# Longer plain head for the first feed-forward block, SiLU condition rows kept in DRAM, and re-paced modulation and fill work

A Trainium2 kernel in Tile, reviewed for correctness before it was run.

## The reference

~~~python
import math
import jax, jax.numpy as jnp
from jax import lax
import numpy as np
D_MODEL = 1024
BATCH = 1
SEQ = 128
DEPTH = 2
DEC_BATCH = 1
DEC_SEQ = 512
PAST_LEN = 128
GRID_W = 64
POS_BASE = 10000.0
EPS = 1e-6
N_MOD = 9
D_FF = 2816
N_HEADS_A = 16
HEAD_DIM_A = 64
D_INNER_A = N_HEADS_A * HEAD_DIM_A
N_GROUPS_A = 2
D_STATE = 128
CONV_A = 5
SSD_CHUNK = 128
D_XBC = D_INNER_A + 2 * N_GROUPS_A * D_STATE
POOL_WINDOWS = (2, 4, 8, 16)
N_POOL_GROUPS = len(POOL_WINDOWS)
POOL_GROUP_DIM = 128
D_POOL = N_POOL_GROUPS * POOL_GROUP_DIM
D_IN_EVEN = D_INNER_A + D_XBC + 2 * N_HEADS_A + D_POOL
D_OUT_EVEN = D_INNER_A + D_POOL
N_HEADS_C = 8
MLP_CHUNK = 128
D_C = 1024
HEAD_DIM_C = D_C // N_HEADS_C
D_D = 1024
CONV_D = 31
D_IN_ODD = 2 * D_C + 2 * D_D
D_OUT_ODD = D_C + D_D
N_EVEN = (DEPTH + 1) // 2
N_ODD = DEPTH // 2
kernel_name = 'hybrid_ssd_pool_gmlp_conformer_diffusion_step'
def rms_norm(x, g):
    xf = x.astype(jnp.float32)
    y = xf * lax.rsqrt(jnp.mean(xf * xf, axis=-1, keepdims=True) + EPS)
    return (y * g.astype(jnp.float32)).astype(x.dtype)
def layer_norm(x, g, b):
    xf = x.astype(jnp.float32)
    xc = xf - jnp.mean(xf, axis=-1, keepdims=True)
    y = xc * lax.rsqrt(jnp.mean(xc * xc, axis=-1, keepdims=True) + EPS)
    return (y * g.astype(jnp.float32) + b.astype(jnp.float32)).astype(x.dtype)
def modulate(h, shift, scale):
    return h * (1.0 + scale[:, None, :]) + shift[:, None, :]
def swiglu(h, w_gate, w_up, w_down):
    return (jax.nn.silu(h @ w_gate) * (h @ w_up)) @ w_down
def depthwise_conv_centred(x, w, b):
    k = w.shape[0]
    y = lax.conv_general_dilated(x, w.astype(x.dtype)[:, None, :], window_strides=(1,),
                                 padding=[(k // 2, k // 2)],
                                 dimension_numbers=('NWC', 'WIO', 'NWC'),
                                 feature_group_count=x.shape[-1])
    return y + b
def grid_position_code(n_tokens, dtype):
    rows = n_tokens // GRID_W
    quarter = D_MODEL // 4
    freqs = jnp.exp(-math.log(POS_BASE) * jnp.arange(quarter, dtype=jnp.float32) / quarter)
    row = jnp.broadcast_to(jnp.arange(rows, dtype=jnp.float32)[:, None], (rows, GRID_W)).reshape(-1)
    col = jnp.broadcast_to(jnp.arange(GRID_W, dtype=jnp.float32)[None, :], (rows, GRID_W)).reshape(-1)
    ang_r = row[:, None] * freqs
    ang_c = col[:, None] * freqs
    return jnp.concatenate([jnp.sin(ang_r), jnp.cos(ang_r), jnp.sin(ang_c), jnp.cos(ang_c)],
                           axis=-1).astype(dtype)
def ssd_chunked(x, dt, a_neg, bmat, cmat, h0):
    b, L, H, P = x.shape
    G, N = bmat.shape[2], bmat.shape[3]
    E = H // G
    Q = SSD_CHUNK
    nc = L // Q
    f32 = jnp.float32
    dt = dt.astype(f32)
    xd = (x.astype(f32) * dt[..., None]).reshape(b, nc, Q, G, E, P)
    a_cs = jnp.cumsum((dt * a_neg).reshape(b, nc, Q, G, E), axis=2)
    bm = bmat.astype(f32).reshape(b, nc, Q, G, N)
    cm = cmat.astype(f32).reshape(b, nc, Q, G, N)
    seg = a_cs[:, :, :, None] - a_cs[:, :, None, :]
    lower = jnp.tril(jnp.ones((Q, Q), dtype=bool))[None, None, :, :, None, None]
    lmat = jnp.exp(jnp.where(lower, seg, -jnp.inf))
    scores = jnp.einsum('bclgn,bcsgn->bclsg', cm, bm)
    y_diag = jnp.einsum('bclsge,bcsgep->bclgep', scores[..., None] * lmat, xd)
    decay_to_end = jnp.exp(a_cs[:, :, -1:] - a_cs)
    states = jnp.einsum('bcsgn,bcsgep->bcgepn', bm, xd * decay_to_end[..., None])
    chunk_decay = jnp.exp(a_cs[:, :, -1])
    def step(h, inp):
        dec, st = inp
        return h * dec[..., None, None] + st, h
    h_last, h_prev = lax.scan(step, h0.astype(f32).reshape(b, G, E, P, N),
                              (jnp.moveaxis(chunk_decay, 1, 0), jnp.moveaxis(states, 1, 0)))
    h_prev = jnp.moveaxis(h_prev, 0, 1)
    y_off = jnp.einsum('bclgn,bcgepn->bclgep', cm, h_prev) * jnp.exp(a_cs)[..., None]
    y = (y_diag + y_off).reshape(b, L, H, P)
    return y, h_last.reshape(b, H, P, N)
def multiscale_pool(u, pool_w, pool_scale):
    b, L, _ = u.shape
    ug = u.astype(jnp.float32).reshape(b, L, N_POOL_GROUPS, POOL_GROUP_DIM)
    cs = jnp.concatenate([jnp.zeros((b, 1, N_POOL_GROUPS, POOL_GROUP_DIM), jnp.float32),
                          jnp.cumsum(ug, axis=1)], axis=1)
    t = jnp.arange(L)
    outs = []
    for gi, win in enumerate(POOL_WINDOWS):
        lo = jnp.clip(t - win // 2, 0, L)
        hi = jnp.clip(t - win // 2 + win, 0, L)
        cs_g = cs[:, :, gi]
        mean = (cs_g[:, hi] - cs_g[:, lo]) / (hi - lo).astype(jnp.float32)[None, :, None]
        outs.append(mean - ug[:, :, gi])
    pooled = jnp.stack(outs, axis=2)
    mixed = jnp.einsum('blgc,gcd->blgd', pooled, pool_w.astype(jnp.float32)).reshape(b, L, D_POOL)
    return (mixed * pool_scale.astype(jnp.float32)).astype(u.dtype)
def ssd_pool_mixer(h, h0, w_in, conv_w, conv_b, dt_bias, a_log, d_skip, ssd_norm_g,
                   pool_w, pool_scale, w_out):
    b, L, _ = h.shape
    z, xbc, dt_raw, pool_in = jnp.split(
        h @ w_in, [D_INNER_A, D_INNER_A + D_XBC, D_INNER_A + D_XBC + 2 * N_HEADS_A], axis=-1)
    xbc = jax.nn.silu(depthwise_conv_centred(xbc, conv_w, conv_b))
    xs, bm, cm = jnp.split(xbc, [D_INNER_A, D_INNER_A + N_GROUPS_A * D_STATE], axis=-1)
    xs = xs.reshape(b, L, N_HEADS_A, HEAD_DIM_A)
    bm = bm.reshape(b, L, N_GROUPS_A, D_STATE)
    cm = cm.reshape(b, L, N_GROUPS_A, D_STATE)
    dt = jax.nn.softplus(dt_raw.reshape(b, L, 2, N_HEADS_A).astype(jnp.float32)
                         + dt_bias.astype(jnp.float32))
    a_neg = -jnp.exp(a_log.astype(jnp.float32))
    y_f, hf = ssd_chunked(xs, dt[:, :, 0], a_neg[0], bm, cm, h0[:, 0])
    flip = lambda t: jnp.flip(t, axis=1)
    y_b, hb = ssd_chunked(flip(xs), flip(dt[:, :, 1]), a_neg[1], flip(bm), flip(cm), h0[:, 1])
    y = (y_f + flip(y_b)).astype(h.dtype) + d_skip[:, None] * xs
    y_a = rms_norm(y.reshape(b, L, D_INNER_A) * jax.nn.silu(z), ssd_norm_g)
    y_p = multiscale_pool(pool_in, pool_w, pool_scale)
    out = jnp.concatenate([y_a, y_p], axis=-1) @ w_out
    return out, jnp.stack([hf, hb], axis=1)
def gmlp_conv_mixer(h, w_in, v_ln_g, v_ln_b, sp_w, sp_b, dw_w, dw_b, cn_g, cn_b, w_out):
    b, L, _ = h.shape
    u, v, ga, gg = jnp.split(h @ w_in, [D_C, 2 * D_C, 2 * D_C + D_D], axis=-1)
    u = jax.nn.gelu(u)
    v = layer_norm(jax.nn.gelu(v), v_ln_g, v_ln_b)
    vc = v.reshape(b, L // MLP_CHUNK, MLP_CHUNK, N_HEADS_C, HEAD_DIM_C)
    sv = jnp.einsum('hts,bcshd->bcthd', sp_w, vc) + sp_b.T[None, None, :, :, None]
    y_c = u * sv.reshape(b, L, D_C)
    glu = ga * jax.nn.sigmoid(gg)
    y_d = jax.nn.silu(layer_norm(depthwise_conv_centred(glu, dw_w, dw_b), cn_g, cn_b))
    return jnp.concatenate([y_c, y_d], axis=-1) @ w_out
def setup_inputs(seed: int = 0) -> dict:
    key = jax.random.key(seed)
    k = jax.random.split(key, 32)
    f32 = jnp.float32
    def nrm(i, shape, scale=1.0):
        return jax.random.normal(k[i], shape, f32) * scale
    def near_one(i, shape):
        return 1.0 + 0.02 * jax.random.normal(k[i], shape, f32)
    dt0 = jnp.exp(jax.random.uniform(k[14], (N_EVEN, 2, N_HEADS_A), f32,
                                     math.log(1e-3), math.log(1e-1)))
    return {
        'x_prompt': nrm(0, (BATCH, SEQ, D_MODEL)),
        'x_sample': nrm(1, (DEC_BATCH, DEC_SEQ, D_MODEL)),
        'c': nrm(2, (DEC_BATCH, D_MODEL)),
        'state_ssd': nrm(3, (DEC_BATCH, N_EVEN, 2, N_HEADS_A, HEAD_DIM_A, D_STATE), 0.5),
        'c_ctx': nrm(4, (D_MODEL,)),
        'w_mod': nrm(5, (DEPTH, D_MODEL, N_MOD * D_MODEL), 0.5 * D_MODEL ** -0.5),
        'b_mod': nrm(6, (DEPTH, N_MOD * D_MODEL), 0.02),
        'norm_g': near_one(7, (DEPTH, 3, D_MODEL)),
        'ffn_w_gate': nrm(8, (DEPTH, 2, D_MODEL, D_FF), D_MODEL ** -0.5),
        'ffn_w_up': nrm(9, (DEPTH, 2, D_MODEL, D_FF), D_MODEL ** -0.5),
        'ffn_w_down': nrm(10, (DEPTH, 2, D_FF, D_MODEL), D_FF ** -0.5),
        'ev_w_in': nrm(11, (N_EVEN, D_MODEL, D_IN_EVEN), D_MODEL ** -0.5),
        'ev_conv_w': nrm(12, (N_EVEN, CONV_A, D_XBC), CONV_A ** -0.5),
        'ev_conv_b': nrm(13, (N_EVEN, D_XBC), 0.02),
        'ev_dt_bias': dt0 + jnp.log(-jnp.expm1(-dt0)),
        'ev_a_log': jnp.log(jax.random.uniform(k[15], (N_EVEN, 2, N_HEADS_A), f32, 1.0, 16.0)),
        'ev_d_skip': near_one(16, (N_EVEN, N_HEADS_A)),
        'ev_ssd_norm_g': near_one(17, (N_EVEN, D_INNER_A)),
        'ev_pool_w': nrm(18, (N_EVEN, N_POOL_GROUPS, POOL_GROUP_DIM, POOL_GROUP_DIM), POOL_GROUP_DIM ** -0.5),
        'ev_pool_scale': near_one(19, (N_EVEN, D_POOL)),
        'ev_w_out': nrm(20, (N_EVEN, D_OUT_EVEN, D_MODEL), D_OUT_EVEN ** -0.5),
        'od_w_in': nrm(21, (N_ODD, D_MODEL, D_IN_ODD), D_MODEL ** -0.5),
        'od_v_ln_g': near_one(22, (N_ODD, D_C)),
        'od_v_ln_b': nrm(23, (N_ODD, D_C), 0.02),
        'od_sp_w': nrm(24, (N_ODD, N_HEADS_C, MLP_CHUNK, MLP_CHUNK), MLP_CHUNK ** -0.5),
        'od_sp_b': near_one(25, (N_ODD, N_HEADS_C, MLP_CHUNK)),
        'od_dw_w': nrm(26, (N_ODD, CONV_D, D_D), CONV_D ** -0.5),
        'od_dw_b': nrm(27, (N_ODD, D_D), 0.02),
        'od_cn_g': near_one(28, (N_ODD, D_D)),
        'od_cn_b': nrm(29, (N_ODD, D_D), 0.02),
        'od_w_out': nrm(30, (N_ODD, D_OUT_ODD, D_MODEL), D_OUT_ODD ** -0.5),
        'final_norm_g': near_one(31, (D_MODEL,)),
    }
def reference(x_prompt, x_sample, c, state_ssd, c_ctx, w_mod, b_mod, norm_g,
              ffn_w_gate, ffn_w_up, ffn_w_down, ev_w_in, ev_conv_w, ev_conv_b,
              ev_dt_bias, ev_a_log, ev_d_skip, ev_ssd_norm_g, ev_pool_w, ev_pool_scale,
              ev_w_out, od_w_in, od_v_ln_g, od_v_ln_b, od_sp_w, od_sp_b, od_dw_w, od_dw_b,
              od_cn_g, od_cn_b, od_w_out, final_norm_g):
    def trunk(x, cond, ssd_init):
        sc = jax.nn.silu(cond)
        finals = []
        for i in range(DEPTH):
            m = (sc @ w_mod[i] + b_mod[i]).reshape(cond.shape[0], N_MOD, D_MODEL)
            hn = modulate(rms_norm(x, norm_g[i, 0]), m[:, 0], m[:, 1])
            x = x + 0.5 * m[:, 2][:, None] * swiglu(hn, ffn_w_gate[i, 0], ffn_w_up[i, 0], ffn_w_down[i, 0])
            hn = modulate(rms_norm(x, norm_g[i, 1]), m[:, 3], m[:, 4])
            j = i // 2
            if i % 2 == 0:
                mix, fin = ssd_pool_mixer(hn, ssd_init[:, j], ev_w_in[j], ev_conv_w[j], ev_conv_b[j],
                                          ev_dt_bias[j], ev_a_log[j], ev_d_skip[j], ev_ssd_norm_g[j],
                                          ev_pool_w[j], ev_pool_scale[j], ev_w_out[j])
                finals.append(fin)
            else:
                mix = gmlp_conv_mixer(hn, od_w_in[j], od_v_ln_g[j], od_v_ln_b[j], od_sp_w[j], od_sp_b[j],
                                      od_dw_w[j], od_dw_b[j], od_cn_g[j], od_cn_b[j], od_w_out[j])
            x = x + m[:, 5][:, None] * mix
            hn = modulate(rms_norm(x, norm_g[i, 2]), m[:, 6], m[:, 7])
            x = x + 0.5 * m[:, 8][:, None] * swiglu(hn, ffn_w_gate[i, 1], ffn_w_up[i, 1], ffn_w_down[i, 1])
        return rms_norm(x, final_norm_g), jnp.stack(finals, axis=1)
    b_ctx = x_prompt.shape[0]
    zero_state = jnp.zeros((b_ctx, N_EVEN, 2, N_HEADS_A, HEAD_DIM_A, D_STATE), x_prompt.dtype)
    y_prompt, ctx_states = trunk(x_prompt, c_ctx[None, :], zero_state)
    new_state_ssd = ctx_states.astype(x_prompt.dtype)
    x_lat = x_sample + grid_position_code(x_sample.shape[1], x_sample.dtype)[None]
    y_sample, _ = trunk(x_lat, c, state_ssd)
    return (y_prompt, y_sample, new_state_ssd)
_first_inputs = setup_inputs
def setup_inputs(seed=0):
    import zlib
    import numpy as np
    out = dict(_first_inputs(seed))
    spreads = {}
    factors = {'ev_d_skip': 8.0,
     'ev_ssd_norm_g': 8.0,
     'ev_pool_scale': 8.0,
     'od_v_ln_g': 8.0,
     'od_v_ln_b': 8.0,
     'od_sp_b': 8.0,
     'od_dw_b': 8.0,
     'od_cn_g': 8.0,
     'od_cn_b': 8.0,
     'final_norm_g': 2.903}
    for name, (base, spread) in spreads.items():
        noise = np.random.default_rng([zlib.crc32(name.encode()), seed]).standard_normal(out[name].shape)
        drawn = base * np.exp(spread * noise) if base else spread * noise
        out[name] = __import__('jax').numpy.asarray(drawn.astype(out[name].dtype))
    for name, factor in factors.items():
        out[name] = (out[name] * factor).astype(out[name].dtype)
    return out
_narrow_inputs = setup_inputs
def setup_inputs(seed=0):
    out = dict(_narrow_inputs(seed))
    wider = {'ev_d_skip': 4.21,
     'ev_ssd_norm_g': 3.93,
     'ev_pool_scale': 6.19,
     'od_v_ln_g': 8.68,
     'od_v_ln_b': 8.7,
     'od_sp_b': 8.84,
     'od_cn_g': 8.06,
     'od_cn_b': 9.04,
     'final_norm_g': 3.28}
    for name, times in wider.items():
        mean = out[name].mean()
        out[name] = (mean + times * (out[name] - mean)).astype(out[name].dtype)
    return out
_drawn_inputs = setup_inputs
def setup_inputs(seed=0):
    import zlib
    import numpy as np
    out = dict(_drawn_inputs(seed))
    spreads = {}
    factors = {}
    for name, (base, spread) in spreads.items():
        noise = np.random.default_rng([zlib.crc32(name.encode()), seed]).standard_normal(out[name].shape)
        drawn = base * np.exp(spread * noise) if base else spread * noise
        out[name] = __import__('jax').numpy.asarray(drawn.astype(out[name].dtype))
    for name, factor in factors.items():
        out[name] = (out[name] * factor).astype(out[name].dtype)
    return out
~~~

## The kernel before

This version passed the check below.

Parts that the change does not touch are left out, as marked.

~~~python
from contextlib import ExitStack
import numpy as np
import concourse.bass as bass
import concourse.bacc as bacc
import concourse.tile as tile
from concourse import mybir
from concourse.bass_utils import run_bass_kernel_spmd
F32 = mybir.dt.float32
F32R = mybir.dt.float32r
AF = mybir.ActivationFunctionType
ALU = mybir.AluOpType
PSUM = bass.MemoryType.PSUM
P = 128
D = 1024
KC = 8
T = 640
TH = 320
NP_TOK = 128
NCH = 5
DFF = 2816
NJ = 22
DEPTH = 2
NMOD = 9
NH = 16
EPS = 1e-6
WB = 9
RB = 4
NSTD = 3
TAP_EARLY = 400
NORM_EARLY = 200
PE_TAPS = 16
RW = 655 + PE_TAPS - 4
REPS = 1
OB = 21
XW_EARLY = 600
CONV_LATE = 3000
CONV_AT = (1, 2, 3, 4, 5, 7, 9, 11)
SV_LAG = 2
LN_STEPS = ((0, 'sum', 0), (0, 'sum', 1), (0, 'mean', 0), (0, 'mean', 1), (3, 'sq', 0), (5, 'sq', 1), (7, 'var', 1), (11, 'var', 0))
Y_AT = (1, 3)
XS0 = 2
ACT_TAP = (6, 12)
DT_EARLY = 100
SIDE = ((-2, 'dt'), (3, 'b'), (5, 'cum'), (6, 'sc'))
PRE = (2, 1)
FILL_SEQ = ('x2', 'x3', 'z0', 'x4', 'z1', 'p0', 'z2', 'x5', 'z3', 'x6', 'z4', 'x7', 'z5', 'p1', 'z6', 'p2', 'z7', 'p3')
FILLS = ((2, 0, 3), (2, 1, 1), (3, 0, 1), (3, 0, 1), (2, 1, 2), (2, 0, 2), (1, 1, 1), (2, 0, 4))
EI_SEQ = tuple(range(4 + XS0)) + tuple(dict(x=4, z=12, p=20)[n[0]] + int(n[1]) for n in FILL_SEQ)
GRID_W = 64
GROUPS = ((0, 6), (6, 11), (11, 16), (16, 22))
POOL_WINDOWS = (2, 4, 8, 16)
CONV_A = 5
CONV_D = 31
A, B = 0, 1
SL = (slice(0, TH), slice(TH, T))
SEGS = (((0, 128, 1), (128, 320, 0)), ((320, 640, 0),))
CV = {}
_o = 0
# ... lines 59 to 63 left out
NCV = _o
def build(tc, ap):
    nc = tc.nc
    V, S, TE, G = nc.vector, nc.scalar, nc.tensor, nc.gpsimd
    ctx = ExitStack()
    with ctx:
        ctx.enter_context(tc.manual_schedule(engines={mybir.EngineType.PE}))
        cpool = ctx.enter_context(tc.tile_pool(name="consts", bufs=1))
        wpool = ctx.enter_context(tc.tile_pool(name="weights", bufs=1))
        xpool = ctx.enter_context(tc.tile_pool(name="xres", bufs=KC))
        spool = ctx.enter_context(tc.tile_pool(name="slabs", bufs=8))
        tpool = ctx.enter_context(tc.tile_pool(name="temps", bufs=10))
        pspool = ctx.enter_context(tc.tile_pool(name="psum", bufs=8, space=PSUM))
        state = {"pool": None, "ctx": None}
        uid = [0]
        def nm(p):
            uid[0] += 1
            return f"{p}_{uid[0]}"
        def slab(dt=F32, cols=T):
            return state["pool"].tile([P, cols], dt, tag="s", name=nm("slab"))
        def pair():
            return spool.tile([P, 2, T], F32R, tag="s", name=nm("pair"))
        def quad():
            return spool.tile([P, 4, TH], F32R, tag="s", name=nm("quad"))
        class Rows:
            def __init__(self):
# ... lines 90 to 105 left out
        def open_phase(bufs):
            state["ctx"] = ExitStack()
            state["pool"] = state["ctx"].enter_context(tc.tile_pool(name=nm("phase"), bufs=bufs, reuse_waits="tile"))
        def close_phase():
            if state["ctx"] is not None:
                state["ctx"].close()
                while yclose:
                    yclose.pop().close()
                state["ctx"] = None
        def tmp(cols=TH, dt=F32):
            return tpool.tile([P, cols], dt, tag="t", name=nm("tmp"))
        def psum(cols=512):
            return pspool.tile([P, cols], F32, tag="ps", name=nm("ps"))
        cv = cpool.tile([P, NCV], F32, name="cv")
        cst = cpool.tile([P, 3, P], F32, name="cst")
        ident, tri_le, tri_ge = cst[:, 0, :], cst[:, 1, :], cst[:, 2, :]
        ones_d = cpool.tile([P, P], F32, name="ones_d")
        ones_1 = cpool.tile([P, P], F32, name="ones_1")
        dummy = cpool.tile([P, 1], F32, name="dummy")
        eps_t = cpool.tile([P, 1], F32, name="eps_t")
        mod = cpool.tile([P, DEPTH, NMOD, KC, 2], F32, name="mod")
# ... lines 127 to 129 left out
        def cvc(name, i):
            o = CV[name] + i
            return cv[:, o:o + 1]
        units = {}
        plan = []
        def add_unit(key, src, n, m):
            units[key] = (src, n, m)
            plan.append(key)
        for L in range(DEPTH):
            def ffn_units(f):
                for gi, (j0, j1) in enumerate(GROUPS):
                    for j in range(j0, j1):
                        if j < NSTD:
                            add_unit(("g", L, f, j), ap["wg"][L, f, j], 8, 128)
                            add_unit(("u", L, f, j), ap["wu"][L, f, j], 8, 128)
                        else:
                            add_unit(("s", L, f, j), ap["wgu"][L, f, j - NSTD], 8, 128)
                    for m in range(8):
                        add_unit(("d", L, f, gi, m), ap["wd"][L, f, m, :, j0 * P:j1 * P], j1 - j0, 128)
            ffn_units(0)
            if L == 0:
                add_unit(("ei", "dt"), ap["wdt"], 8, 32)
                for j in EI_SEQ:
                    add_unit(("ei", j), ap["wei"][j], 8, 128)
                for m in range(8):
                    add_unit(("eop", m), ap["weo"][m, :, 8 * P:12 * P], 4, 128)
                for m in range(8):
                    add_unit(("eoa", m), ap["weo"][m, :, 0:8 * P], 8, 128)
            else:
                for j in range(8):
                    add_unit(("oga", j), ap["woi"][8 + j], 8, 128)
# ... lines 161 to 171 left out
        loaded = {}
        wpos = [0]
        LOOK = 2
        def raw_tile(src, n, m):
            raw = wpool.tile([P, n, m], F32, tag="raw", name=nm("wr"), bufs=RB)
# ... lines 177 to 180 left out
        def w_split(src, n, m, **kw):
            pool = kw.pop("pool", wpool)
            hi = pool.tile([P, n, m], F32R, name=nm("wh"), **kw)
            lo = pool.tile([P, n, m], F32R, name=nm("wl"), **kw)
# ... lines 185 to 189 left out
        def sums_load(key):
            src, n, m = units[key]
            ph = state["pool"]
            s31 = ph.tile([P, 8, m], F32, tag="s31", name=nm("ws"), bufs=2)
# ... lines 194 to 199 left out
            loaded[key] = dict(P1=half(x1, 1), P2=half(x1, 0), s31=s31, g=g)
        def sums_split(key):
            src, n, m = units[key]
            ph, l = state["pool"], loaded[key]
            s31, g = l.pop("s31"), l.pop("g")
            u1 = raw_tile(src[:, 12 * m:16 * m], 4, m)
            x2 = w_split(s31, 8, m, tag="w", bufs=WB)
            V.tensor_add(s31[:, 0:4, :], g[:, 4:8, :], s31[:, 4:8, :])
            V.tensor_add(s31[:, 4:8, :], g[:, 0:4, :], s31[:, 0:4, :])
            x3 = w_split(s31, 8, m, tag="w", bufs=WB)
            x4 = w_split(u1, 4, m, tag="w2", bufs=4, pool=ph)
            l.update(P7=half(x2, 0), P5=half(x2, 1), P6=half(x3, 0), P3=half(x3, 1), P4=x4)
        def load_sums(key):
            sums_load(key)
            sums_split(key)
        def load_unit(key, raw=None):
            if key[0] == "s":
                load_sums(key)
                return
            src, n, m = units[key]
            raw = load_raw(key) if raw is None else raw
            loaded[key] = w_split(raw, n, m, tag="w", bufs=WB)
        def prefetch(i):
            while wpos[0] < len(plan) and wpos[0] <= i:
                load_unit(plan[wpos[0]])
                wpos[0] += 1
        index = {k: i for i, k in enumerate(plan)}
        def W(key):
            i, left = index[key], LOOK
            prefetch(i)
            while i + 1 < len(plan) and left > 0:
                i += 1
                left -= 2 if plan[i][0] == "s" else 1
                if wpos[0] <= i and plan[i][0] == "s" and not state.get("sums"):
                    break
                prefetch(i)
            return loaded[key]
        crow, junk = [], []
        def open_mod():
            crow[:] = [state["pool"].tile([P, D], F32, tag=f"crow{i}", name=nm("crow"), bufs=1) for i in range(2)]
            junk[:] = [state["pool"].tile([P, D], mybir.dt.bfloat16, tag="junk", name=nm("junk"), bufs=1)]
            for i, t in enumerate(crow):
                nc.scalar.dma_start(out=t, in_=ap["cc"][i].partition_broadcast(P))
                S.activation(out=t, in_=t, func=AF.Silu)
            mod_load()
        def mod_items():
            for L in range(DEPTH):
                for idxs in ((0, 1), (2,), (3, 4), (5,), (6, 7), (8,)):
                    if L == 0 and idxs == (0, 1):
                        continue
                    for c in range(KC):
                        for idx in idxs:
                            yield L, idx, c
        items = mod_items()
        done = set()
        ahead = []
        def mod_load():
            it = next(items, None) if not ahead else None
            if it is not None:
                L, idx, c = it
                w = wpool.tile([P, D], F32, tag="raw", name=nm("wm"), bufs=RB)
                nc.sync.dma_start(out=w, in_=ap["wm"][L, idx * KC + c])
                ahead.append((it, w))
        def mod_item():
            (L, idx, c), w = ahead.pop()
            with tc.issue_after(state["paced"]):
                for cond in range(2):
                    V.tensor_tensor_reduce(out=junk[0], in0=w, in1=crow[cond], scale=1.0,
                                           scalar=cvc("b_mod", L * 72 + idx * KC + c), op0=ALU.mult, op1=ALU.add,
                                           accum_out=mod[:, L, idx, c, cond:cond + 1])
# ... lines 270 to 277 left out
        credit = [0.0]
        def pump(n):
            credit[0] += n
            while credit[0] >= 1.0:
# ... lines 282 to 284 left out
        def need_item(L, idx, c):
            while (L, idx, c) not in done:
                mod_item()
        def need_mod(L, idx):
# ... lines 289 to 292 left out
        x = [xpool.tile([P, T], F32, tag="x", name=nm("x")) for _ in range(KC)]
        acc = [None, None]
        def stats(H, src):
            sq = tmp()
            S.activation(out=sq, in_=src, func=AF.Square)
            if acc[H] is None:
                acc[H] = sq
            else:
                V.tensor_add(acc[H], acc[H], sq)
        def finish(H):
# ... lines 303 to 323 left out
        def mm3(ps, wh, wl, xh, xl, start, stop):
            TE.matmul(ps, lhsT=wh, rhs=xh, start=start, stop=False)
            TE.matmul(ps, lhsT=wh, rhs=xl, start=False, stop=False)
            TE.matmul(ps, lhsT=wl, rhs=xh, start=False, stop=stop)
        def run_units(H, keys, hn, kouter=False, mid=None):
            pss = []
            ws = []
            for key in keys:
                ws.append(W(key))
                pss.append(psum())
            def one(i, k):
                wh, wl = ws[i]
                m = units[keys[i]][2]
                mm3(pss[i][:m, :TH], wh[k], wl[k], hn.hi(k, H), hn.lo(k, H), k == 0, k == 7)
            if kouter:
                for k in range(8):
                    for i in range(len(keys)):
                        one(i, k)
                    if mid and k in mid:
                        mid[k]()
            else:
                for i in range(len(keys)):
                    for k in range(8):
                        one(i, k)
# ... lines 348 to 364 left out
        def out_add(m, key, sh, sl, L, gidx, late):
            n = len(sh)
            w, ps = W(key), {H: psum() for H in (A, B)}
            y = state["pool"].tile([P, T], F32, tag="hf", name=nm("y"), bufs=2)
            for ks in ((range(n - late), range(n - late, n)) if late else (range(n),)):
                for H in (A, B):
                    out_mms(H, ps[H], w, sh, sl, ks, n)
            need_item(L, gidx, m)
            for H in (A, B):
                o = SL[H].start
                for (a, b, cond) in SEGS[H]:
                    S.activation(out=y[:, a:b], in_=ps[H][:, a - o:b - o], func=AF.Copy, scale=mcol(L, gidx, m, cond))
            G.dma_start(out=x[m], in_=y, accum_op=ALU.add)
        def out_phase(keys, sh, sl, L, gidx, last, nxt=None, lag=3, rate=0):
            if not last:
                for m in range(8):
                    out_add(m, keys[m], sh, sl, L, gidx, 1 if m == 0 else 0)
                    pump(rate)
                return None
            seq = []
            for i in range(8 + lag):
                if i < 8:
                    seq.append((A, i))
                if i >= lag:
                    seq.append((B, i - lag))
            ra = None
            for (H, m) in seq:
                out_task(H, m, keys[m], sh, sl, L, gidx, True)
                if H == A and m == 5:
                    S.activation(out=dummy, in_=acc[A][:, 0:1], func=AF.Sqrt)
# ... lines 395 to 401 left out
        def boundary(first_keys, L, isc, ish, prev, kind):
# ... lines 403 to 405 left out
            def nxt(H, rs, cs):
                if cs[0] == 0 and H == A:
                    prefetch(index[first_keys[-1]])
                    hn.append(kind())
                for c in cs:
                    if H == A and c < 2:
                        with tc.high_priority(offset=NORM_EARLY):
                            apply_mod(H, c, rs, L, isc, ish, hn[0])
                    else:
                        apply_mod(H, c, rs, L, isc, ish, hn[0])
            prev(nxt)
# ... lines 417 to 421 left out
        def startup(keys):
            sctx = ExitStack()
            sctx.enter_context(tc.manual_schedule(engines={mybir.EngineType.PE, mybir.EngineType.SP,
                                                           mybir.EngineType.Activation, mybir.EngineType.DVE}))
            sp = sctx.enter_context(tc.tile_pool(name="startup", bufs=1, side="right"))
            ccol = sp.tile([P, 2 * KC], F32, name="ccol")
            nc.scalar.dma_start(out=ccol, in_=ap["ccol"])
            posr = sp.tile([P, 4, 8], F32, name="posr")
            posc = sp.tile([P, 4, 64], F32, name="posc")
# ... lines 431 to 434 left out
            msel = sp.tile([P, 2], F32, name="msel")
            nc.scalar.dma_start(out=msel, in_=ap["msel"])
            wms = [sp.tile([P, KC, 512], F32, name=f"wm0_{b}") for b in range(4)]
            raws = [load_raw(key) for key in keys]
            for c in range(KC):
                nc.sync.dma_start(out=x[c], in_=ap["xT"][:, c, :])
            for b in range(4):
                nc.sync.dma_start(out=wms[b], in_=ap["wm0"][b].rearrange("p (k m) -> p k m", m=512))
            scol = sp.tile([P, KC, 32], F32, name="scol")
            G.memset(scol, 0.0)
            S.activation(out=scol[:, :, 0:2], in_=ccol.rearrange("p (k c) -> p k c", c=2), func=AF.Silu)
            bps = {}
            def block(b):
# ... lines 448 to 453 left out
            def block_sum(b):
                r = sp.tile([P, 512], F32, tag="r", name=nm("r"), bufs=2)
# ... lines 456 to 472 left out
            def prep(c):
# ... lines 474 to 478 left out
                sqs[c] = sp.tile([P, T], F32, tag="sq", name=nm("sq"), bufs=4)
# ... lines 480 to 484 left out
            rs = sp.tile([P, T], F32, name="rs0")
# ... lines 486 to 502 left out
            def unit(i):
                load_unit(keys[i], raws[i])
                ws.append(loaded[keys[i]])
            def main(H, cs):
                for c in cs:
                    xh, xl = hn.hi(c, H), hn.lo(c, H)
                    for n, (l, r) in enumerate(((0, xh), (1, xh), (0, xl))):
                        for w, ps in zip(ws, pss[H]):
                            TE.matmul(ps[:, :TH], lhsT=w[l][c], rhs=r, start=(c == 0 and n == 0),
                                      stop=(c == 7 and n == 2))
            S.activation(out=dummy, in_=eps_t, func=AF.Sqrt)
            for i in range(len(keys)):
                unit(i)
            for c in range(KC):
# ... lines 517 to 525 left out
            block_mod(0)
            wpos[0] = len(keys)
            pss = {H: [psum() for _ in keys] for H in (A, B)}
            apply_group(A, (0, 1))
            V.reciprocal(rs[:, SL[B]], rs[:, SL[B]])
            apply_group(B, (0, 1))
            for b in range(4):
# ... lines 533 to 543 left out
                if b == 1:
                    prefetch(len(keys))
            sctx.close()
            return hn, pss
        RATES = {(0, 0): (1.1, 1.2), (0, 1): (0.5, 1.0), (1, 0): (0.9, 1.0), (1, 1): (1.0, 1.0)}
        NEEDS = {(0, 0): (2, 3, 4, 5, 6, 7), (0, 1): (8,), (1, 0): (2, 3, 4, 5, 6, 7), (1, 1): (8,)}
        CHAIN = (("P1", "P6", "P7", "P4"), ("P5", "P3"), ("P2",))
        def product_order(js, lead=()):
# ... lines 552 to 554 left out
            for j in lead:
                for c in (0, 2):
                    since[j, c] = len(out)
                    out.append((j, CHAIN[c][0]))
                    at[j][c] += 1
            while any(at[j][c] < len(CHAIN[c]) for j in js for c in range(3)):
                t = len(out)
                live = [j for j in js if any(at[j][c] < len(CHAIN[c]) for c in range(3))][:2]
                cand = [(j, c) for j in live for c in range(3) if at[j][c] < len(CHAIN[c])]
                cand = [(j, c) for j, c in cand if c == 0 or at[j][0] > 0]
                ready = [jc for jc in cand if t - since.get(jc, -9) >= 3]
                j, c = ready[0] if ready else min(cand, key=lambda jc: since.get(jc, -9))
                out.append((j, CHAIN[c][at[j][c]]))
                since[j, c] = t
                at[j][c] += 1
            return out
        def ffn(L, f, prev):
            isc, ish, ig = (1, 0, 2) if f == 0 else (7, 6, 8)
            keys = [[("g", L, f, j), ("u", L, f, j)] for j in range(NSTD)]
            rate_j, rate_m = RATES[L, f]
            hts = {}
            def h_tile(j):
                hts[j] = state["pool"].tile([P, 2, T], F32R, tag="h", name=nm("h"), bufs=6)
            def post(H, j, pg, pu):
                if j not in hts:
                    h_tile(j)
                sg = tmp()
                state["silu"] = S.activation(out=sg, in_=pg[:, :TH], func=AF.Silu).ins
                V.tensor_mul(sg, sg, pu[:, :TH])
                split(sg, hts[j][:, 0, SL[H]], hts[j][:, 1, SL[H]])
            if prev is None:
                hn, pss = startup(keys[0] + keys[1][:1])
                open_phase(1)
                open_mod()
                for H in (A, B):
                    post(H, 0, pss[H][0], pss[H][1])
                for H in (A, B):
                    pu, = run_units(H, keys[1][1:], hn)
                    post(H, 1, pss[H][2], pu)
            else:
                hn, pa = boundary(keys[0] + keys[1], L, isc, ish, prev, Quads)
                open_phase(1)
                post(A, 0, pa[0], pa[1])
                post(A, 1, pa[2], pa[3])
                for j in range(2):
                    pb = run_units(B, keys[j], hn)
                    post(B, j, pb[0], pb[1])
                with tc.issue_after(state["silu"]):
                    open_mod()
            ph = state["pool"]
            def full(kh, H):
                t = ph.tile([P, 4, TH], F32, tag="h", name=nm("full"), bufs=6)
                V.tensor_add(t, hn.t[kh, H][0], hn.t[kh, H][1])
                return t
            def t_split(src, pool, tag, bufs):
                kw = dict(tag=tag, bufs=bufs) if bufs else dict(tag=tag)
                hi = pool.tile([P, 4, TH], F32R, name=nm("th"), **kw)
                lo = pool.tile([P, 4, TH], F32R, name=nm("tl"), **kw)
                split(src, hi, lo)
                return hi, lo
            sums_load(("s", L, f, NSTD))
            f12, f22, f11 = full(0, B), full(1, B), full(0, A)
            V.tensor_sub(f22, f22, f12)
            V.tensor_sub(f12, f11, f12)
            V.scalar_tensor_tensor(out=f11, in0=f22, scalar=-1.0, in1=f11, op0=ALU.mult, op1=ALU.subtract)
            X = dict(P1=hn.t[0, A], P2=hn.t[1, A], P3=hn.t[1, B])
            X["P5"] = t_split(f12, ph, "T", 6)
            X["P6"] = t_split(f11, ph, "T", 6)
            X["P7"] = t_split(f22, ph, "T", 6)
            for j in range(2, NSTD):
                for H in (A, B):
                    pg, pu = run_units(H, keys[j], hn)
                    post(H, j, pg, pu)
            f21 = full(1, A)
            V.scalar_tensor_tensor(out=f21, in0=f11, scalar=-1.0, in1=f21, op0=ALU.mult, op1=ALU.subtract)
            sums_load(("s", L, f, NSTD + 1))
            sums_split(("s", L, f, NSTD))
            X["P4"] = t_split(f21, spool, "s", None)
            sums_split(("s", L, f, NSTD + 1))
            wpos[0] = index["s", L, f, NSTD + 1] + 1
            state["sums"] = True
            def tap(src):
                t = tmp()
                S.copy(t, src[:, :TH])
                return t
            def products(js, lead=()):
                bank, got, ended = {}, {}, set()
                for j, p in product_order(js, lead):
                    if p == "P1":
                        W(("s", L, f, j))
                    wh, wl = loaded["s", L, f, j][p]
                    xh, xl = X[p]
                    b = "a" if p in CHAIN[0] else "c" if p in CHAIN[1] else "b"
                    if (j, b) not in bank:
                        bank[j, b] = psum()
                    ps = bank[j, b]
                    first = p in ("P1", "P5", "P2")
                    final = p in ("P4", "P3", "P2")
                    for k in range(4):
                        for n, (l, r) in enumerate(((wh, xh), (wh, xl), (wl, xh))):
                            TE.matmul(ps[:, :TH], lhsT=l[k], rhs=r[:, k, :], start=(first and k == 0 and n == 0),
                                      stop=(k == 3 and n == 2), skip_group_check=True)
                    with tc.high_priority(offset=TAP_EARLY):
                        if p in ("P1", "P6", "P7", "P5"):
                            got[j, p] = tap(ps)
                        if p == "P2":
                            V.tensor_add(got[j, "P1"], ps[:, :TH], got[j, "P1"])
                            S.activation(out=got[j, "P1"], in_=got[j, "P1"], func=AF.Silu)
                        if p == "P3":
                            V.tensor_add(got[j, "P6"], ps[:, :TH], got[j, "P6"])
                            S.activation(out=got[j, "P6"], in_=got[j, "P6"], func=AF.Silu)
                        if (p == "P7" and (j, "P5") in got) or (p == "P5" and (j, "P7") in got):
                            V.tensor_add(got[j, "P7"], got[j, "P7"], got[j, "P5"])
                        ended.add((j, p))
                        if p in ("P4", "P3") and (j, "P4") in ended and (j, "P3") in ended:
                            hf = ph.tile([P, T], F32, tag="hf", name=nm("hf"), bufs=2)
                            V.scalar_tensor_tensor(out=hf[:, SL[A]], in0=bank[j, "a"][:, :TH], scalar=-1.0, in1=got[j, "P1"],
                                                   op0=ALU.mult, op1=ALU.mult)
                            V.scalar_tensor_tensor(out=hf[:, SL[B]], in0=got[j, "P7"], scalar=-1.0,
                                                   in1=got[j, "P6"], op0=ALU.mult, op1=ALU.mult)
                            h_tile(j)
                            split(hf, hts[j][:, 0, :], hts[j][:, 1, :])
                    if p == "P1":
                        pump(rate_j)
            for gi, (j0, j1) in enumerate(GROUPS):
                products(range(max(j0, NSTD), j1), (NSTD, NSTD + 1) if gi == 0 else ())
                if gi == len(GROUPS) - 1:
                    state["sums"] = False
                    for need in NEEDS[L, f]:
                        need_mod(L, need)
                if gi < len(GROUPS) - 1:
                    out_phase([("d", L, f, gi, m) for m in range(8)], [hts[j][:, 0, :] for j in range(j0, j1)],
                              [hts[j][:, 1, :] for j in range(j0, j1)], L, ig, False, rate=rate_m)
            def last(nxt):
                j0, j1 = GROUPS[-1]
                out_phase([("d", L, f, len(GROUPS) - 1, m) for m in range(8)], [hts[j][:, 0, :] for j in range(j0, j1)],
                          [hts[j][:, 1, :] for j in range(j0, j1)], L, ig, True, nxt)
            return last
        def c5(t):
            return t.rearrange("p (c t) -> p c t", t=P)
        def psum5():
            return ((psum(), 0, 3), (psum(), 3, 5))
        def ps5_at(ps, c, rows=slice(0, P)):
            t, c0, _ = ps[0] if c < 3 else ps[1]
            return t[rows, (c - c0) * P:(c - c0 + 1) * P]
        def even(prev):
            first = [("ei", "dt"), ("ei", 0), ("ei", 1), ("ei", 2)]
# ... lines 702 to 704 left out
            def big(name, shape, dt=F32):
                return ph.tile(shape, dt, tag=name, name=nm(name), bufs=1)
            def pad_tile(n, zeros):
                t = ph.tile([P, n], F32, tag="s", name=nm("pad"))
                for a, b in zeros:
                    G.memset(t[:, a:b], 0.0)
                return t
            def fill(H, ps, pad, p0, s0):
                o = SL[H].start
                for (a, b, cond) in SEGS[H]:
                    d = a + p0 if cond == 1 else a - P + s0
                    S.copy(pad[:, d:d + b - a], ps[:, a - o:b - o])
            pads = {}
# ... lines 718 to 721 left out
            def conv_post(H, u, ps, defer=False):
# ... lines 723 to 727 left out
                pad = pads.pop(u)
                ci = u + 8 if u < 4 else u - 4
                ac = ph.tile([P, 642], F32, tag="s", name=nm("cacc"))
                if ACT_TAP[0] <= u < ACT_TAP[1]:
                    S.activation(out=ac, in_=pad[:, 0:642], func=AF.Identity, scale=cvc("ev_cw", ci),
                                 bias=cvc("ev_cb", ci))
                else:
                    V.tensor_scalar(out=ac, in0=pad[:, 0:642], scalar1=cvc("ev_cw", ci), scalar2=cvc("ev_cb", ci),
                                    op0=ALU.mult, op1=ALU.add)
                for i in range(1, CONV_A):
                    V.scalar_tensor_tensor(out=ac, in0=pad[:, i:i + 642], scalar=cvc("ev_cw", i * 12 + ci), in1=ac,
                                           op0=ALU.mult, op1=ALU.add)
                convs.append((u, ac))
                if not defer:
                    conv_silu()
            def conv_silu():
                while convs:
                    u, ac = convs.pop(0)
                    o = slab(F32)
                    S.activation(out=o[:, 0:128], in_=ac[:, 0:128], func=AF.Silu)
                    S.activation(out=o[:, 128:640], in_=ac[:, 130:642], func=AF.Silu)
                    if u < 4:
                        bc[u] = o
                    else:
                        xs[u - 4] = o
            pooled = {}
            yph, ypl = {}, {}
            def pool_post(H, u, ps):
# ... lines 756 to 765 left out
                for step in range(g + 1):
                    nx = ph.tile([P, 664], F32, tag="s", name=nm("pl"))
                    if step == 0:
                        V.tensor_add(nx[:, 1:664], pad[:, 0:663], pad[:, 1:664])
                        lo, hi = 1, 664
                    else:
                        V.tensor_add(nx[:, lo + sh:hi - sh], cur[:, lo:hi - 2 * sh], cur[:, lo + 2 * sh:hi])
                        lo, hi = lo + sh, hi - sh
# ... lines 774 to 799 left out
            dtr = ph.tile([32, T], F32, tag="s", name="dtr")
# ... lines 801 to 956 left out
            def st_part(j):
# ... lines 958 to 966 left out
                fin = ph.tile([P, 2, P], F32, tag="fin", name=nm("fin"), bufs=1)
# ... lines 968 to 983 left out
            def head_part(h):
# ... lines 985 to 990 left out
                E = slab(F32)
# ... lines 992 to 1037 left out
            for j in range(8):
                F = FILLS[j]
# ... lines 1040 to 1083 left out
        def odd(prev):
# ... lines 1085 to 1088 left out
            ones_q = ph.tile([P, P], F32, tag="ones", name="ones_q", bufs=1)
            G.memset(ones_q, 1.0 / 32)
            vctx = ExitStack()
            vp = vctx.enter_context(tc.tile_pool(name="vpool", bufs=1, side="right", reuse_waits="tile"))
            vbig = vp.tile([P, NCH, D], F32, name="vbig")
            spw = vp.tile([P, 8, P], F32, name="spw")
            spb = vp.tile([P, 8, P], F32, name="spb")
            vst = vp.tile([P, NCH, 2, 6], F32, name="vst")
            vmv = vp.tile([P, NCH, 2], F32, name="vmv")
            vrs = vp.tile([P, NCH, 1], F32, name="vrs")
# ... lines 1099 to 1102 left out
            cw = vp.tile([P, 8, 8, 4], F32, name="cw")
            nc.scalar.dma_start(out=cw, in_=ap["dw4"].rearrange("p (j m q) -> p j m q", m=8, q=4))
            id4 = vp.tile([P, 32], F32, name="id4")
# ... lines 1106 to 1108 left out
            def rep_next():
# ... lines 1110 to 1112 left out
                R = [ph.tile([P, RW], F32, tag="s", name=nm("rep")) for _ in range(4)]
# ... lines 1114 to 1117 left out
                dg = ph.tile([P, ng * 4, 32], F32, tag="s", name=nm("diag"))
# ... lines 1119 to 1121 left out
            def conv(j):
                pad = pads.pop(j)
                R, dg = reps.pop(j)
                ac = ph.tile([P, 655], F32, tag="s", name=nm("cacc"))
# ... lines 1126 to 1148 left out
            def glu_post(H, j, pga, pgg):
                if H == A:
                    t = ph.tile([P, 685], F32, tag="s", name=nm("pad"))
# ... lines 1152 to 1235 left out
            yp = yctx.enter_context(tc.tile_pool(name="ypool", bufs=10, side="right", reuse_waits="tile"))
            ydh, ydl = [], []
            for j in range(8):
                ydh.append(yp.tile([P, T], F32R, tag="s", name=nm("ydh")))
                ydl.append(slab(F32R) if j >= 2 else yp.tile([P, T], F32R, tag="s", name=nm("ydl")))
# ... lines 1241 to 1269 left out
            def ln_out(H):
# ... lines 1271 to 1273 left out
                for j in range(8):
                    t = tmp()
                    V.scalar_tensor_tensor(out=t, in0=co[j][:, SL[H]], scalar=cvc("cn_g", j), in1=rs,
                                           op0=ALU.mult, op1=ALU.mult)
                    S.activation(out=t, in_=t, func=AF.Silu, bias=cvc("cn_b", j))
                    split(t, ydh[j][:, SL[H]], ydl[j][:, SL[H]])
            steps = {}
            for at, f, H in LN_STEPS:
                steps.setdefault(at, []).append((f, H))
            fs = dict(sum=ln_sum, mean=ln_mean, sq=ln_sq, var=ln_var)
            for i in range(16):
                for f, H in steps.get(i, ()):
                    fs[f](H)
                out_task((A, B)[i % 2], i // 2, ("ooc", i // 2), ych, ycl, 1, 5, False)
            for f, H in steps.get(16, ()):
                fs[f](H)
            yclose.append(yctx)
            def last(nxt):
                out_phase([("ood", m) for m in range(8)], ydh, ydl, 1, 5, True, nxt)
# ... lines 1293 to 1311 left out
def constants():
# ... lines 1313 to 1326 left out
    pinv = np.zeros((4, T), f)
    for gi, win in enumerate(POOL_WINDOWS):
        for o, n in ((0, NP_TOK), (NP_TOK, T - NP_TOK)):
            t = np.arange(n)
            lo = np.clip(t - win // 2, 0, n)
            hi = np.clip(t - win // 2 + win, 0, n)
            pinv[gi, o:o + n] = f(1.0) / (hi - lo).astype(f)
    msel = np.zeros((P, 2), f)
    for g in range(4):
        msel[32 * g, 0] = 1.0
        msel[32 * g + 1, 1] = 1.0
    return dict(cst=cst, sel=sel, msel=msel, id4=np.tile(np.eye(32, dtype=f), (4, 1)), posr=posr, posc=posc, pinv=pinv)
def layout(i):
    i = {k: np.asarray(v) for k, v in i.items()}
    c = np.ascontiguousarray
    r = {}
    xt = np.concatenate([i["x_prompt"][0], i["x_sample"][0]], axis=0).T
    r["xT"] = c(xt.reshape(KC, P, T).transpose(1, 0, 2))
    for k, n in (("wg", "ffn_w_gate"), ("wu", "ffn_w_up")):
        r[k + "_all"] = c(i[n].reshape(DEPTH, 2, KC, P, NJ, P).transpose(0, 1, 4, 3, 2, 5).reshape(DEPTH, 2, NJ, P, D))
        r[k] = c(r[k + "_all"][:, :, :NSTD])
    g, u = (r.pop(k)[:, :, NSTD:].reshape(DEPTH, 2, NJ - NSTD, P, 2, D // 2) for k in ("wg_all", "wu_all"))
    r["wgu"] = c(np.stack([u[..., 0, :], g[..., 1, :], g[..., 0, :], u[..., 1, :]], axis=4)
                 .reshape(DEPTH, 2, NJ - NSTD, P, 2 * D))
    r["wd"] = c(i["ffn_w_down"].reshape(DEPTH, 2, NJ, P, KC, P).transpose(0, 1, 4, 3, 2, 5)
                .reshape(DEPTH, 2, KC, P, NJ * P))
    def blocks(w):
        k, m = w.shape
        return c(w.reshape(k // P, P, m // P, P).transpose(2, 1, 0, 3).reshape(m // P, P, k))
    w = i["ev_w_in"][0]
    zz, bx, bb, bd, bp = w[:, 0:1024], w[:, 1024:2048], w[:, 2048:2560], w[:, 2560:2592], w[:, 2592:3104]
    r["wei"] = blocks(np.concatenate([bb, bx, zz, bp], axis=1))
    r["wdt"] = c(bd.reshape(KC, P, 32).transpose(1, 0, 2).reshape(P, 256))
# ... lines 1360 to 1366 left out
    r["ccol"] = c(np.stack([i["c"][0], i["c_ctx"]], axis=1).reshape(KC, P, 2).transpose(1, 0, 2).reshape(P, 2 * KC))
    r["cc"] = c(np.stack([i["c"][0], i["c_ctx"]], axis=0))
    r["cvec"] = c(np.concatenate([
        chunk_cols(i["b_mod"]), chunk_cols(i["norm_g"]), chunk_cols(i["final_norm_g"]),
# ... lines 1371 to 1383 left out
def kernel(**inputs):
    arrays = layout(inputs)
    nc = bacc.Bacc("TRN2", target_bir_lowering=False, num_devices=1, dynamic_dma_scratch_size=2048)
    ap = {k: nc.dram_tensor(f"in_{k}", v.shape, F32, kind="ExternalInput").ap() for k, v in arrays.items()}
    ap["yT"] = nc.dram_tensor("out_y", (P, KC, T), F32, kind="ExternalOutput").ap()
    ap["ns"] = nc.dram_tensor("out_s", (2, P, D), F32, kind="ExternalOutput").ap()
# ... lines 1390 to 1397 left out
~~~

## The change

The first feed-forward block now computes four gate/up column blocks with plain matmuls before it switches to the seven-product scheme, which gives the weight and activation sums more time to be built. The SiLU of the two condition rows is computed once, stored in a small DRAM tile and broadcast back in later phases, so ScalarE does not recompute it. Modulation items are issued during the first six of each eight output blocks at a proportionally higher rate. In the even mixer the last pool unit moves ahead of the last z unit, so that its longer chain finishes sooner.

~~~diff
--- before.py
+++ after.py
@@ -25,8 +25,9 @@
 EPS = 1e-6
 WB = 9
 RB = 4
 NSTD = 3
+HEAD = {(0, 0): 4}
 TAP_EARLY = 400
 NORM_EARLY = 200
 PE_TAPS = 16
 RW = 655 + PE_TAPS - 4
@@ -42,9 +43,9 @@
 ACT_TAP = (6, 12)
 DT_EARLY = 100
 SIDE = ((-2, 'dt'), (3, 'b'), (5, 'cum'), (6, 'sc'))
 PRE = (2, 1)
-FILL_SEQ = ('x2', 'x3', 'z0', 'x4', 'z1', 'p0', 'z2', 'x5', 'z3', 'x6', 'z4', 'x7', 'z5', 'p1', 'z6', 'p2', 'z7', 'p3')
+FILL_SEQ = ('x2', 'x3', 'z0', 'x4', 'z1', 'p0', 'z2', 'x5', 'z3', 'x6', 'z4', 'x7', 'z5', 'p1', 'z6', 'p2', 'p3', 'z7')
 FILLS = ((2, 0, 3), (2, 1, 1), (3, 0, 1), (3, 0, 1), (2, 1, 2), (2, 0, 2), (1, 1, 1), (2, 0, 4))
 EI_SEQ = tuple(range(4 + XS0)) + tuple(dict(x=4, z=12, p=20)[n[0]] + int(n[1]) for n in FILL_SEQ)
 GRID_W = 64
 GROUPS = ((0, 6), (6, 11), (11, 16), (16, 22))
@@ -73,8 +74,9 @@
         xpool = ctx.enter_context(tc.tile_pool(name="xres", bufs=KC))
         spool = ctx.enter_context(tc.tile_pool(name="slabs", bufs=8))
         tpool = ctx.enter_context(tc.tile_pool(name="temps", bufs=10))
         pspool = ctx.enter_context(tc.tile_pool(name="psum", bufs=8, space=PSUM))
+        dpool = ctx.enter_context(tc.tile_pool(name="rows", bufs=1, space=bass.MemoryType.DRAM))
         state = {"pool": None, "ctx": None}
         uid = [0]
         def nm(p):
             uid[0] += 1
@@ -138,9 +140,9 @@
         for L in range(DEPTH):
             def ffn_units(f):
                 for gi, (j0, j1) in enumerate(GROUPS):
                     for j in range(j0, j1):
-                        if j < NSTD:
+                        if j < HEAD.get((L, f), NSTD):
                             add_unit(("g", L, f, j), ap["wg"][L, f, j], 8, 128)
                             add_unit(("u", L, f, j), ap["wu"][L, f, j], 8, 128)
                         else:
                             add_unit(("s", L, f, j), ap["wgu"][L, f, j - NSTD], 8, 128)
@@ -233,15 +235,22 @@
                 if wpos[0] <= i and plan[i][0] == "s" and not state.get("sums"):
                     break
                 prefetch(i)
             return loaded[key]
-        crow, junk = [], []
+        crow, junk, kept = [], [], []
         def open_mod():
             crow[:] = [state["pool"].tile([P, D], F32, tag=f"crow{i}", name=nm("crow"), bufs=1) for i in range(2)]
             junk[:] = [state["pool"].tile([P, D], mybir.dt.bfloat16, tag="junk", name=nm("junk"), bufs=1)]
             for i, t in enumerate(crow):
-                nc.scalar.dma_start(out=t, in_=ap["cc"][i].partition_broadcast(P))
-                S.activation(out=t, in_=t, func=AF.Silu)
+                if kept:
+                    nc.scalar.dma_start(out=t, in_=kept[0][i].partition_broadcast(P))
+                else:
+                    nc.scalar.dma_start(out=t, in_=ap["cc"][i].partition_broadcast(P))
+                    S.activation(out=t, in_=t, func=AF.Silu)
+            if not kept:
+                kept.append(dpool.tile([2, D], F32, name="silu_rows"))
+                for i, t in enumerate(crow):
+                    nc.scalar.dma_start(out=kept[0][i:i + 1], in_=t[0:1, :])
             mod_load()
         def mod_items():
             for L in range(DEPTH):
                 for idxs in ((0, 1), (2,), (3, 4), (5,), (6, 7), (8,)):
@@ -378,9 +387,10 @@
         def out_phase(keys, sh, sl, L, gidx, last, nxt=None, lag=3, rate=0):
             if not last:
                 for m in range(8):
                     out_add(m, keys[m], sh, sl, L, gidx, 1 if m == 0 else 0)
-                    pump(rate)
+                    if m < 6:
+                        pump(rate * 8 / 6)
                 return None
             seq = []
             for i in range(8 + lag):
                 if i < 8:
@@ -569,9 +579,10 @@
                 at[j][c] += 1
             return out
         def ffn(L, f, prev):
             isc, ish, ig = (1, 0, 2) if f == 0 else (7, 6, 8)
-            keys = [[("g", L, f, j), ("u", L, f, j)] for j in range(NSTD)]
+            head = HEAD.get((L, f), NSTD)
+            keys = [[("g", L, f, j), ("u", L, f, j)] for j in range(head)]
             rate_j, rate_m = RATES[L, f]
             hts = {}
             def h_tile(j):
                 hts[j] = state["pool"].tile([P, 2, T], F32R, tag="h", name=nm("h"), bufs=6)
@@ -611,28 +622,28 @@
                 hi = pool.tile([P, 4, TH], F32R, name=nm("th"), **kw)
                 lo = pool.tile([P, 4, TH], F32R, name=nm("tl"), **kw)
                 split(src, hi, lo)
                 return hi, lo
-            sums_load(("s", L, f, NSTD))
+            sums_load(("s", L, f, head))
             f12, f22, f11 = full(0, B), full(1, B), full(0, A)
             V.tensor_sub(f22, f22, f12)
             V.tensor_sub(f12, f11, f12)
             V.scalar_tensor_tensor(out=f11, in0=f22, scalar=-1.0, in1=f11, op0=ALU.mult, op1=ALU.subtract)
             X = dict(P1=hn.t[0, A], P2=hn.t[1, A], P3=hn.t[1, B])
             X["P5"] = t_split(f12, ph, "T", 6)
             X["P6"] = t_split(f11, ph, "T", 6)
             X["P7"] = t_split(f22, ph, "T", 6)
-            for j in range(2, NSTD):
+            for j in range(2, head):
                 for H in (A, B):
                     pg, pu = run_units(H, keys[j], hn)
                     post(H, j, pg, pu)
             f21 = full(1, A)
             V.scalar_tensor_tensor(out=f21, in0=f11, scalar=-1.0, in1=f21, op0=ALU.mult, op1=ALU.subtract)
-            sums_load(("s", L, f, NSTD + 1))
-            sums_split(("s", L, f, NSTD))
+            sums_load(("s", L, f, head + 1))
+            sums_split(("s", L, f, head))
             X["P4"] = t_split(f21, spool, "s", None)
-            sums_split(("s", L, f, NSTD + 1))
-            wpos[0] = index["s", L, f, NSTD + 1] + 1
+            sums_split(("s", L, f, head + 1))
+            wpos[0] = index["s", L, f, head + 1] + 1
             state["sums"] = True
             def tap(src):
                 t = tmp()
                 S.copy(t, src[:, :TH])
@@ -676,9 +687,9 @@
                             split(hf, hts[j][:, 0, :], hts[j][:, 1, :])
                     if p == "P1":
                         pump(rate_j)
             for gi, (j0, j1) in enumerate(GROUPS):
-                products(range(max(j0, NSTD), j1), (NSTD, NSTD + 1) if gi == 0 else ())
+                products(range(max(j0, head), j1), (head, head + 1) if gi == 0 else ())
                 if gi == len(GROUPS) - 1:
                     state["sums"] = False
                     for need in NEEDS[L, f]:
                         need_mod(L, need)
@@ -1343,9 +1354,9 @@
     xt = np.concatenate([i["x_prompt"][0], i["x_sample"][0]], axis=0).T
     r["xT"] = c(xt.reshape(KC, P, T).transpose(1, 0, 2))
     for k, n in (("wg", "ffn_w_gate"), ("wu", "ffn_w_up")):
         r[k + "_all"] = c(i[n].reshape(DEPTH, 2, KC, P, NJ, P).transpose(0, 1, 4, 3, 2, 5).reshape(DEPTH, 2, NJ, P, D))
-        r[k] = c(r[k + "_all"][:, :, :NSTD])
+        r[k] = c(r[k + "_all"][:, :, :max(NSTD, *HEAD.values())])
     g, u = (r.pop(k)[:, :, NSTD:].reshape(DEPTH, 2, NJ - NSTD, P, 2, D // 2) for k in ("wg_all", "wu_all"))
     r["wgu"] = c(np.stack([u[..., 0, :], g[..., 1, :], g[..., 0, :], u[..., 1, :]], axis=4)
                  .reshape(DEPTH, 2, NJ - NSTD, P, 2 * D))
     r["wd"] = c(i["ffn_w_down"].reshape(DEPTH, 2, NJ, P, KC, P).transpose(0, 1, 4, 3, 2, 5)
~~~

## The check

The check is the build for the chip, then a run in the instruction-level simulator with its race detector on. The run must end, and the outputs must be finite and agree with the reference within bounds. The ways it can end:

A. it passes
B. a data race: two accesses to the same memory (SBUF, PSUM or DRAM) that nothing orders, a PSUM bank conflict among them
C. a semaphore race: a wait that different increments can meet, or an increment or clear that is not ordered with a wait and can change what the wait sees
D. deadlock or hang: instructions wait on each other for ever, whether the build finds the cycle, the simulator stops, or the run times out
E. NaN or inf turns up in an output or on the way
F. wrong values: finite, but they differ from the reference by more than the check allows
G. a read of memory that was never written or still holds another tile's data, or an access out of bounds
H. the build refuses the kernel: no space, an operand or instruction that the hardware rules do not allow, or a check of the builder such as low-precision accumulation
I. the chip stops the program with an error

## The review, before the run

**Plan and indices, block (0,0).** The plan becomes g0,u0,g1,u1,g2,u2,g3,u3,s4,s5,d….
- `W(u2)` prefetches up to index 7. `W(g3)` and `W(u3)` then meet s4 at index 8 and break, because `state["sums"]` is unset.
- `wpos[0] = index["s", L, f, head + 1] + 1` moves 8 to 10, exactly past the two units loaded by hand.
- `ap["wg"][L, f, 3]` exists, since `layout` keeps `max(NSTD, *HEAD.values())` = 4 blocks.
- `wgu` still starts at block 3, and `j - NSTD` still indexes it. Its entry 0 is simply unused in (0,0).

**Tag "h", 6 slots.** First writes run h0,h1,f12,f22,f11,h2,h3,f21,h4,h5.
- h3 is the seventh. It needs f12 or f22, which are released after the P5 and P7 splits. Those go into six fresh "T" slots and wait for no matmul of blocks 2 or 3.
- f21 takes the other freed slot. h4 and h5 take those of f11 and f21.
- f21 now waits behind h3, but P4 also needs the two `spool` slots of `hn.t[0, B]`. Those come free only after block 3's B half, which precedes every product in PE order. There is no cycle.

**Tag "w", 9 slots.**
- While block 2 runs: g2, u2, s4's x1 and g3 fill 8, and u3's hi takes the ninth. u3's lo waits for block 2, which needs only g2 and u2.
- Next: s4 x1, g3, u3 and s5 x1 make 8. x2's lo waits for block 3.
- After that, s5's x2/x3 wait for the lead products (4,P1),(4,P2),(5,P1),(5,P2), whose operands already exist.
- `W(s5)` now queues d0 and d1 early, but they come last in tag order and no product needs them.

**Tag "raw", 4 slots.** The modulation tile and s4's `g` are held, so g3 and u3 use the other two. With s5's `g` there are three held, leaving one slot for s4's `u1`. This matches the old peak.

**Product order.** With js = {4,5} and both in `lead`, the order after the lead is 4P6,4P5,5P6,4P7,4P3,5P7,4P4,5P5,5P4,5P3. P4 before P3 for j=5 is covered by the `ended` test, and P7 before P5 by the two-way test on `got`. Taps need at most 8 of 10 `tmp` slots. The bank roles in `products` are unchanged.

**DRAM rows.**
- ACT writes `t` with Silu, and a DMA stores `t[0:1, :]` into row i. Later phases read `kept[0][i].partition_broadcast(P)`.
- All partitions of `t` hold the same row, so storing partition 0 is enough. Both rows are written before any read.
- The Trainium skill's "DMA: Bandwidth & Descriptors" says a shared queue does not order a read after a write, so a completion wait is required. Because this is a pool tile, the tracker should supply it, and the source `crow` is released only after the store.
- The remaining doubt is whether the broadcast view keeps its link to the tile.
- In later phases `crow` is already SiLU'd and is not activated twice.

**Pacing.** Six pumps of rate·8/6 equal eight of rate. For (0,0) the credit is 18·1.1 + 28.8 = 48.6, and six indices of 8 items need 48. At the first output phase two items are done and 1.6 are added per m, ahead of `need_item`. Any shortfall is caught by `need_item` and `need_mod`. After (0,1), 82 items are done, of which 26 belong to layer 1, and the next boundary needs 16.

**Fill order.** `EI_SEQ` is derived from `FILL_SEQ`, so the weight plan should follow consumption. Counting half-tasks, `FILLS` sums to 35. If `PRE` gives three halves, that covers all 36, and p3 and z7 fall in j=7 as its last four halves. z7 is then ready by the end of that trip in either order. `pool_post` takes several "s" slots ahead of z7's slab. If those slots waited for the last y, which needs z7, the build would find a deadlock. The consumer lines and the slot count are not shown. This place deserves the least trust.

**Numerics.** One more plain block replaces a seven-product block, which cannot worsen the error. Nothing new can overflow.

A 0.79, B 0.03, C 0.01, D 0.07, E 0.01, F 0.03, G 0.02, H 0.04, I 0.00

Forecast: A

## The result

The version passed the check. It also gave the right result on a Trainium2 chip.

## Which parts matter

Each of these was run through the same check:

- the change without its part at lines 237 to 243 (from `crow, junk = [], []`) of the kernel before: passed the check

## Why

The full change passed, and its result was also right on a Trainium2 chip. The change without its part at lines 237 to 243, the condition rows, passed too. No run isolates the longer head, the pacing or the fill order. The slips named below were not run.

**DRAM rows.** In the first `open_mod`, Silu writes `t`, then `nc.scalar.dma_start(out=kept[0][i:i + 1], in_=t[0:1, :])` stores it. Later calls read `kept[0][i].partition_broadcast(P)`. Both DMAs use one queue, which would not be enough by itself. `silu_rows` is a pool tile, so the later read gets a wait on the store. The race detector raised nothing and the values agreed, so in this kernel the read through the broadcast view is ordered after the store. Applying Silu in the `kept` branch as well would have given silu(silu(c)) in every later block.

**Weight layout.** `wg` and `wu` grow to `max(NSTD, *HEAD.values())` = 4 blocks, while `wgu` still starts at `NSTD` and is indexed by `j - NSTD`. Block (0,0) skips entry 0 and the other three blocks still use it. Cutting `wgu` at 4 would have dropped block 3, which the other three still read, and with the index unchanged would have moved each lookup one block on, the last one past the end.

**Plan.** `ffn_units` and `ffn` both use `HEAD.get((L, f), NSTD)`, so plan keys and consumer keys agree. `wpos[0] = index["s", L, f, head + 1] + 1` moves from 8 to 10 in block (0,0). Left at `NSTD + 1`, it would become 9, and `W` would load and split the second sum unit again.

**Slots.** Tag "h" has six slots, and the order of first writes is h0, h1, f12, f22, f11, h2, h3, f21, h4, h5.
- h3 waits for f12 or f22. Both are released by splits into six "T" slots that wait for no gate or up matmul of blocks 2 or 3.
- f21 takes the other slot. h4 and h5 take those of f11 and f21, and the six h tiles of group 0 then fill the tag.

Tag "w" has nine slots; the count takes `x1` of `sums_load`, whose split is among the lines left out, to be under this tag. The lo part of u3 waits for block 2. The lo part of block 4's x2 waits for block 3. The lo part of block 5's x2, and its x3, wait for the lead products P1 and P2, whose weights are already split. Each holder comes earlier in PE order than whatever needs the waiter, so no cycle forms.

**Product order.** With only blocks 4 and 5 in the first group, 5P7 comes before 5P5 and 5P4 before 5P3. The two-way test on `got` and the `ended` test accept either order. The first half of that test alone, `p == "P7" and (j, "P5") in got`, would have skipped the P7 + P5 sum for block 5.

**Pacing.** Six pumps of `rate * 8 / 6` add what eight pumps of `rate` added. Block (0,0) earns 18·1.1 + 24·1.2 = 48.6 credits for the 48 items it needs. `need_item` and `need_mod` issue any that are missing, so this part affects timing and not values.

**Fill order.** `EI_SEQ` is derived from `FILL_SEQ`, so the load plan follows the new order. The pass shows that no slot deadlock arises. How many "s" slots were spare is not settled, because the consumer lines are among those left out.

## On a chip

A simulator pass alone leaves open the timing of the DRAM round trip: the Trainium skill's "DMA: Bandwidth & Descriptors" says that two DMAs on one queue are not ordered write-to-read, so the completion wait has to be there on silicon. Here the chip run gave the right result, which agrees with that wait being in place. It does not show by how much time the store precedes the later read.

## The review in hindsight

The forecast was right. Its main support was the slot walk of tags "h" and "w". It found that h3 is the seventh "h" tile and that u3 and block 5's sums overflow nine "w" slots. It then showed that f12 and f22 are released by the splits, and each "w" holder by work earlier in PE order than anything needing the waiter.

Two doubts were left. For the broadcast view of `silu_rows`, the run of the full change was clean, so its read is ordered after the store. The swap of `p3` and `z7` was called the place deserving the least trust, and the deadlock chance of 0.07 fits that. The review said that the consumer lines are not shown and made its count conditional on `PRE`, which is fair. The pass closes the question without showing the slack.

The product order, worked out by hand, and the pacing totals hold when recounted. No real flaw was found.

## What to carry to other kernels

When a boundary constant becomes a per-block value, find every use and sort the uses into kinds: those that must follow the new value (plan, keys, load position), those that must cover the largest value (the cut of `wg` and `wu`) and those that must stay at the old base (here the start of `wgu` and its index). Then list the first writes of each shared tag in code order, and for every tile beyond the slot count name the holder and show that its last reader comes before whatever needs the waiter. When a value goes out to DRAM and is read back, look for a tracked tile or a completion wait, since a shared queue does not order the read after the write.
